# A change to a kernel

A Trainium2 kernel in raw Bass. Each change is traced through the code before it is run; then its result is given, and at the end why.

## The inputs

From the reference program:

~~~python
D_MODEL = 1024
BATCH = 1
SEQ = 1024
DEPTH = 1
DEC_BATCH = 1
DEC_SEQ = 64
PAST_LEN = 2048
CHUNK = 64
MIX_WIDTH = D_MODEL
DN_HEADS = 4
DN_DK = 128
DN_DV = 128
DN_QK = DN_HEADS * DN_DK
DN_WIDTH = DN_HEADS * DN_DV
DN_CONV_CH = 2 * DN_QK + DN_WIDTH
CONV_W = 4
AT_HEADS = 8
AT_DH = 64
AT_WIDTH = AT_HEADS * AT_DH
BAND_CHUNKS = 8
WINDOW = BAND_CHUNKS * CHUNK
BAND = (BAND_CHUNKS + 1) * CHUNK
MAX_REL = 128
N_REL = 2 * MAX_REL + 1
PEER_HEADS = 8
N_KEYS = 128
N_EXPERTS = N_KEYS * N_KEYS
PEER_TOPK = 16
PEER_DKEY = 256
PEER_HALF = PEER_DKEY // 2
PEER_BLOCK = 256
EPS = 1e-6
IN_WIDTH = 3 * AT_WIDTH + DN_CONV_CH + DN_WIDTH + 2 * DN_HEADS
SPLIT_POINTS = [AT_WIDTH, 2 * AT_WIDTH, 3 * AT_WIDTH, 3 * AT_WIDTH + DN_CONV_CH,
                3 * AT_WIDTH + DN_CONV_CH + DN_WIDTH, 3 * AT_WIDTH + DN_CONV_CH + DN_WIDTH + DN_HEADS]
kernel_name = 'hybrid_deltanet_chunkband_peer_step'
_drawn_inputs = setup_inputs
def setup_inputs(seed: int = 0) -> dict:
    key = jax.random.key(seed)
    ks = jax.random.split(key, 24)
    f32 = jnp.float32
    nrm = lambda k, shape, s: jax.random.normal(k, shape, f32) * s
    P = min(WINDOW, PAST_LEN)
    dt = jnp.exp(jax.random.uniform(ks[5], (DEPTH, DN_HEADS), f32, np.log(1e-3), np.log(1e-1)))
    return {
        'x_prompt': nrm(ks[0], (BATCH, SEQ, D_MODEL), 1.0),
        'x_sample': nrm(ks[1], (DEC_BATCH, DEC_SEQ, D_MODEL), 1.0),
        'cache_attn_k': nrm(ks[2], (DEPTH, DEC_BATCH, P, AT_HEADS, AT_DH), 1.0),
        'cache_attn_v': nrm(ks[3], (DEPTH, DEC_BATCH, P, AT_HEADS, AT_DH), 1.0),
        'state_dn_conv': nrm(ks[4], (DEPTH, DEC_BATCH, CONV_W - 1, DN_CONV_CH), 1.0),
        'state_dn': nrm(ks[6], (DEPTH, DEC_BATCH, DN_HEADS, DN_DK, DN_DV), 0.3),
        'ln1': 1.0 + nrm(ks[7], (DEPTH, D_MODEL), 0.02),
        'w_in': nrm(ks[8], (DEPTH, D_MODEL, IN_WIDTH), D_MODEL ** -0.5),
        'conv_w': nrm(ks[9], (DEPTH, CONV_W, DN_CONV_CH), CONV_W ** -0.5),
        'a_log': jnp.log(jax.random.uniform(ks[10], (DEPTH, DN_HEADS), f32, 1.0, 16.0)),
        'dt_bias': dt + jnp.log(-jnp.expm1(-dt)),
        'dn_norm': 1.0 + nrm(ks[11], (DEPTH, DN_DV), 0.02),
        'q_norm': 1.0 + nrm(ks[12], (DEPTH, AT_DH), 0.02),
        'k_norm': 1.0 + nrm(ks[13], (DEPTH, AT_DH), 0.02),
        'rel_bias': nrm(ks[14], (DEPTH, AT_HEADS, N_REL), 0.1),
        'attn_norm': 1.0 + nrm(ks[15], (DEPTH, AT_WIDTH), 0.02),
        'w_out': nrm(ks[16], (DEPTH, MIX_WIDTH, D_MODEL), MIX_WIDTH ** -0.5),
        'ln2': 1.0 + nrm(ks[17], (DEPTH, D_MODEL), 0.02),
        'peer_wq': nrm(ks[18], (DEPTH, D_MODEL, PEER_HEADS * PEER_DKEY), D_MODEL ** -0.5),
        'peer_keys': nrm(ks[19], (DEPTH, PEER_HEADS, 2, N_KEYS, PEER_HALF), PEER_HALF ** -0.5),
        'peer_u': nrm(ks[20], (DEPTH, N_EXPERTS, D_MODEL), D_MODEL ** -0.5),
        'peer_v': nrm(ks[21], (DEPTH, N_EXPERTS, D_MODEL), 0.5),
    }
def setup_inputs(seed=0):
    import zlib
    import numpy as np
    out = dict(_drawn_inputs(seed))
    spreads = {}
    factors = {}
    for name, (base, spread) in spreads.items():
        noise = np.random.default_rng([zlib.crc32(name.encode()), seed]).standard_normal(out[name].shape)
        drawn = base * np.exp(spread * noise) if base else spread * noise
        out[name] = __import__('jax').numpy.asarray(drawn.astype(out[name].dtype))
    for name, factor in factors.items():
        out[name] = (out[name] * factor).astype(out[name].dtype)
    return out
~~~

## The kernel

This version passes the check below. Parts that the changes do not touch are left out, as marked.

~~~python
from contextlib import ExitStack, contextmanager
import numpy as np
import concourse.bass as bass
from concourse import mybir
F32 = mybir.dt.float32
F32R = mybir.dt.float32r
U32 = mybir.dt.uint32
ALU = mybir.AluOpType
ACT = mybir.ActivationFunctionType
AX = mybir.AxisListType
P = 128
D = 1024
# ... lines 13 to 22 left out
H_DN = 4
DK = 128
AT_W = H_AT * DH
DN_W = H_DN * DK
# ... lines 27 to 30 left out
IN_W = 3 * AT_W + CONV_CH + DN_W + 2 * H_DN
C_AK, C_AV, C_DN, C_Z = AT_W, 2 * AT_W, 3 * AT_W, 3 * AT_W + CONV_CH
C_B = C_Z + DN_W
C_A = C_B + H_DN
# ... lines 35 to 41 left out
NK = 128
TOPK = 16
EPS = 1e-6
NEG = -1e30
# ... lines 46 to 52 stand in the diff
DTOK = SEQ - DBASE
GTOK = TOK - DTOK
def rows_of(t):
    return P if t < PT else DEC
class Steps:
    def __init__(self, sem, names):
        self.sem, self.names, self.emitted = sem, list(names), 0
    def at(self, t, name):
        return t * len(self.names) + self.names.index(name) + 1
    def one(self, name):
        assert self.names[self.emitted % len(self.names)] == name, name
        self.emitted += 1
        return 1
# ... lines 66 to 68 left out
def normed_transposed(nc, tag, source, gain, hi, lo, ident_d, eps_d, beside=None, pads=(), keep=None):
# ... lines 70 to 74 left out
    with ExitStack() as ctx:
        def sb(name, shape, dt=F32):
            return ctx.enter_context(nc.sbuf_tensor(f"{tag}_{name}", shape, dt))
        def sem(name):
            return ctx.enter_context(nc.semaphore(f"{tag}_{name}"))
# ... lines 80 to 83 left out
        ident = sb("ident", [P, P])
# ... lines 85 to 89 left out
        act_done = Steps(sem("act_done"), names_act)
        turned = sem("turned")
        dve_done = Steps(sem("dve_done"), names_dve)
# ... lines 93 to 98 left out
        def _(sp):
            sp.dma_start(ident[:, :], ident_d).then_inc(consts, 16)
            sp.dma_start(gain_sb[:, :], gain.to_broadcast([P, D])).then_inc(consts, 16)
# ... lines 102 to 110 left out
            for par in range(2 if keep else 0):
                sp.wait_ge(kept[par], kept_by(NT, par))
# ... lines 113 to 116 left out
            def step(name, *args, **kw):
                nc.scalar.activation(*args, **kw).then_inc(act_done.sem, act_done.one(name))
# ... lines 119 to 159 left out
            def step(name, ins):
                ins.then_inc(dve_done.sem, dve_done.one(name))
# ... lines 162 to 179 left out
def project(nc, I, x_tile, proj, toeplitz, bias, mc):
    w_in = I["w_in"]
    ident_d, eps_d = I["consts"][:, C_IDENT:C_IDENT + P], I["consts"][:, C_EPS:C_EPS + 1]
    with ExitStack() as ctx:
# ... lines 184 to 188 left out
        def sb(name, shape, dt=F32):
            return ctx.enter_context(nc.sbuf_tensor(f"pj_{name}", shape, dt))
        def sem(name):
            return ctx.enter_context(nc.semaphore(f"pj_{name}"))
# ... lines 193 to 203 left out
        def first_high(act):
            nc.scalar.activation(w_hi[:, 0, :, :], w_raw[:, :, :], ACT.Copy).then_inc(w_high, 1)
        def first_low(dve):
            dve.wait_ge(w_high, 1)
            nc.vector.tensor_tensor(w_lo[:, 0, :, :], w_raw[:, :, :], w_hi[:, 0, :, :].bitcast(F32),
                                    ALU.subtract).then_inc(w_low, 1)
# ... lines 210 to 227 left out
        def _(sp):
            def load(cb):
                w = width(cb)
                start = cb * COLS
                sp.dma_start(w_raw[:, :, 0:w], w_view[:, :, bass.ds(start, w)]).then_inc(w_loaded, 16)
# ... lines 233 to 249 left out
        def _(act):
            def body(cb, par):
                if not (isinstance(cb, int) and cb == blocks - 1):
# ... lines 253 to 255 left out
                    nc.scalar.activation(w_hi[:, 1 - par, :, 0:w], w_raw[:, :, 0:w], ACT.Copy).then_inc(w_high, 1)
                w = width(cb)
                for t in range(NT):
                    act.wait_ge(products, cb * NT + t + 1)
                    reach(act, stored[t % RING], (cb * (NT // RING) + t // RING) * 16)
                    nc.scalar.activation(out[:, t % RING, 0:w], psum[:, t % 4, 0:w], ACT.Copy).then_inc(copied, 1)
            each_block(act, body)
        @block.vector
        def _(dve):
            def body(cb, par):
                if not (isinstance(cb, int) and cb == blocks - 1):
                    w = width(cb + 1)
                    dve.wait_ge(w_high, cb + 2)
                    nc.vector.tensor_tensor(w_lo[:, 1 - par, :, 0:w], w_raw[:, :, 0:w],
                                            w_hi[:, 1 - par, :, 0:w].bitcast(F32), ALU.subtract).then_inc(w_low, 1)
# ... lines 271 to 296 left out
def route(nc, hg, hd, wq, keys, ident_d, iota_d, starts_d, sel_i, sel_j, sel_g, eid_u, eid_v, gate_n):
    with ExitStack() as ctx:
        def sb(name, shape, dt=F32):
            return ctx.enter_context(nc.sbuf_tensor(f"rt_{name}", shape, dt))
        def sem(name):
            return ctx.enter_context(nc.semaphore(f"rt_{name}"))
# ... lines 303 to 306 left out
        ident = sb("ident", [P, P])
# ... lines 308 to 335 left out
        top = Steps(sem("top"), ["first8", "rest", "first8_i", "next8", "next8_i"])
        pick_names = ["float", "coded", "rise", "sums", "first8", "rest", "first8_i", "next8", "next8_i", "place_f",
                      "less", "stairs"]
        pick = Steps(sem("pick"), pick_names)
        look = Steps(sem("look"), ["code", "code_i", "start_i", "key_i", "key", "start_f", "second", "hot"])
        final = Steps(sem("final"), ["total", "inv", "gate"])
# ... lines 342 to 345 left out
        def _(sp):
# ... lines 347 to 349 left out
            sp.dma_start(ident[:, :], ident_d).then_inc(consts, 16)
# ... lines 351 to 362 left out
        def _(act):
            act.wait_ge(cleared, 1)
            nc.scalar.preload_act_table_set("exp_and_others")
            def high(hp, h, p):
                act.wait_ge(w_loaded[p], h * 16 + 16)
                reach(act, queried, hp - 1)
                nc.scalar.activation(w_hi[:, p, :, :], w_raw[:, p, :, :], ACT.Copy).then_inc(w_high, 1)
# ... lines 370 to 449 left out
        def _(dve):
# ... lines 451 to 455 left out
            nc.vector.tensor_scalar(starts_nk[:, :], starts[:, :], float(NK), None, ALU.mult).then_inc(cleared, 1)
# ... lines 457 to 469 left out
                def step(name, ins):
                    ins.then_inc(look.sem, 1)
                    dve.wait_ge(look.sem, look.at(h, name))
# ... lines 473 to 484 left out
            def second_keys_of(h):
                dve.wait_ge(looked_up, 2 * h + 2)
                nc.vector.tensor_reduce(chosen[:, 1, :, bass.ds(h * TOPK, TOPK)], hot[:, 1, :, :, :],
                                        AX.X, ALU.add).then_inc(key_sum, 1)
# ... lines 489 to 513 left out
                def step(name, ins, wait=True):
                    ins.then_inc(pick.sem, 1)
                    if wait:
                        dve.wait_ge(pick.sem, pick.at(h, name))
# ... lines 518 to 580 left out
        def _(pool):
            def low(hp, p):
                pool.wait_ge(w_high, hp + 1)
                reach(pool, queried, hp - 1)
                nc.gpsimd.tensor_tensor(w_lo[:, p, :, :], w_raw[:, p, :, :], w_hi[:, p, :, :].bitcast(F32),
                                        ALU.subtract).then_inc(w_low, 1)
            def look_up(h, q, steps, name):
                pool.wait_ge(steps.sem, steps.at(h, name))
                values = rise[:, :, :] if q == 0 else top_f[:, 1, :, :]
                nc.gpsimd.tensor_tensor(hot[:, q, :, :, :], hot[:, q, :, :, :],
                                        values.unsqueeze(2).to_broadcast([P, NT, TOPK, TOPK]),
                                        ALU.mult).then_inc(looked_up, 1)
# ... lines 593 to 613 left out
class FirstExperts:
# ... lines 615 to 620 left out
    def gathered(self, nc, ctx):
        self.ident = ctx.enter_context(nc.sbuf_tensor("ex_ident", [P, P], F32))
        self.spike = ctx.enter_context(nc.sbuf_tensor("ex_spike", [P, 2 * VQ - 1], F32))
        self.h2n = ctx.enter_context(nc.sbuf_tensor("ex_h2n", [P, 2, D], F32))
        self.row_u = ctx.enter_context(nc.sbuf_tensor("ex_row_u", [P, UR, D], F32))
# ... lines 626 to 628 left out
def gate_matrices(nc, sel_i, sel_j, sel_g, iota128_d, gates, u, ahead, u_rows, eid_u, h2_tiles, ident_d, spike_d):
    with ExitStack() as ctx:
        def sb(name, shape, dt=F32):
            return ctx.enter_context(nc.sbuf_tensor(f"gt_{name}", shape, dt))
        def sem(name):
            return ctx.enter_context(nc.semaphore(f"gt_{name}"))
# ... lines 635 to 658 left out
        def _(sp):
# ... lines 660 to 663 left out
            sp.dma_start(ahead.ident[:, :], ident_d).then_inc(ahead.id_loaded, 16)
# ... lines 665 to 675 left out
        def _(dve):
# ... lines 677 to 681 left out
            def body(b, slot, before):
                first = isinstance(b, int) and b == 0
                nc.vector.tensor_scalar(minus_i[:, slot, :], sel_i[:, bass.ds(b * GB + DBASE, GB)], -1.0, None,
                                        ALU.mult).then_inc(negated, 1)
# ... lines 686 to 696 left out
            nc.vector.tensor_tensor(ahead.u_lo[:, :, :, :], ahead.u_raw[:, :, :, :],
                                    ahead.u_hi[:, :, :, :].bitcast(F32), ALU.subtract).then_inc(ahead.u_low, 1)
        @block.gpsimd
        def _(pool):
            def body(b, first):
                for q in range(Q):
# ... lines 703 to 706 left out
                    nc.gpsimd.tensor_tensor(gate_j[:, s:s + 4, :], hot_j[:, s:s + 4, :], spread(sel_g, b, q),
                                            ALU.mult).then_inc(gated, 1)
# ... lines 709 to 734 left out
        def _(act):
            act.wait_ge(consts, 16)
            def body(b, slot, before):
                reach(act, stored[slot], before * 16)
                for q in range(Q):
# ... lines 740 to 753 left out
                    nc.scalar.activation(out[slot][:, :, 4 * q:4 * q + 4],
                                         psum[:, q % 4, :, :].rearrange("p t j -> p j t"), ACT.Copy).then_inc(copied, 1)
            pairs(act, body)
            act.wait_ge(ahead.u_loaded, 16)
            nc.scalar.activation(ahead.u_hi[:, :, :, :], ahead.u_raw[:, :, :, :], ACT.Copy).then_inc(ahead.u_high, 1)
# ... lines 759 to 795 left out
    def put(self, eng, table, time, what, before=False):
# ... lines 797 to 800 left out
def experts(nc, hd, gates, u, v, u_rows, v_rows, x2, h2_tiles, y_rows, ahead, eid_u, eid_v, gate_n):
# ... lines 802 to 807 left out
    with ExitStack() as ctx:
        def sb(name, shape, dt=F32):
            return ctx.enter_context(nc.sbuf_tensor(f"ex_{name}", shape, dt))
        def sem(name):
            return ctx.enter_context(nc.semaphore(f"ex_{name}"))
# ... lines 813 to 819 left out
        ident, spike, row_u, h2n = ahead.ident, ahead.spike, ahead.row_u, ahead.h2n
# ... lines 821 to 846 left out
        with nc.Block() as block:
# ... lines 848 to 903 left out
            def _(act):
                def high(i):
                    act.wait_ge(gated, i + 1)
                    nc.scalar.activation(a_hi[:, i // JG % 2, i % JG, :], act_f[:, i % 2, :], ACT.Copy).then_inc(a_high, 1)
# ... lines 908 to 933 left out
                for s in range(table.steps):
                    if 1 <= s < STEPS:
# ... lines 936 to 938 left out
                        nc.scalar.activation(v_hi[:, :, :], v_raw[:, :, :], ACT.Copy).then_inc(v_high, 1)
# ... lines 940 to 949 left out
                    if s + 1 < GROUPS:
                        act.wait_ge(u_loaded, 16 * (s + 2))
                        act.wait_ge(hidden, JG * (s + 1))
                        nc.scalar.activation(u_hi[:, :, :, :], u_raw[:, :, :, :], ACT.Copy).then_inc(u_high, 1)
                    gathered(s, 3)
            @block.vector
            def _(dve):
                def dot(r):
# ... lines 958 to 963 left out
                    nc.vector.tensor_tensor_reduce(row_u[:, r % UR, :], row_u[:, r % UR, :], h2n[:, n % 2, :], 1.0, 0.0,
                                                   ALU.mult, ALU.add, dots[:, n % 2, r % P:r % P + 1]).then_inc(dotted, 1)
                def gathered(s, place):
                    for r in table.dots.get((s, place), ()):
                        dot(r)
                    for n in table.gates.get((s, place), ()):
# ... lines 970 to 973 left out
                        nc.vector.tensor_tensor(dots[:, n % 2, 0:w], dots[:, n % 2, 0:w], gate_n[:, at:at + w],
                                                ALU.mult).then_inc(g_gated, 1)
                    for n in table.adds.get((s, place), ()):
# ... lines 977 to 979 left out
                        nc.vector.tensor_tensor(xv, xv, psum_g[:, :, :], ALU.add).then_inc(g_added, 1)
                for s in range(table.steps):
                    if 1 <= s < STEPS:
                        dve.wait_ge(v_high, s)
                        nc.vector.tensor_tensor(v_lo[:, :, :], v_raw[:, :, :], v_hi[:, :, :].bitcast(F32),
                                                ALU.subtract).then_inc(v_low, 1)
# ... lines 986 to 988 left out
                    for j in range(JG):
                        i = JG * s + j
                        if s < GROUPS:
                            dve.wait_ge(active, i + 1)
                            by_block = act_f[:, i % 2, :].rearrange("p (b t) -> p b t", t=GB)
                            nc.vector.tensor_tensor(by_block, by_block, gate[:, :, j, :], ALU.mult).then_inc(gated, 1)
                        gathered(s, 1 + 2 * j)
                        if s < GROUPS:
                            dve.wait_ge(a_high, i + 1)
                            nc.vector.tensor_tensor(a_lo[:, s % 2, j, :], act_f[:, i % 2, :],
                                                    a_hi[:, s % 2, j, :].bitcast(F32), ALU.subtract).then_inc(a_low, 1)
                        gathered(s, 2 + 2 * j)
                    if s + 1 < GROUPS:
                        dve.wait_ge(u_high, s + 2)
                        nc.vector.tensor_tensor(u_lo[:, :, :, :], u_raw[:, :, :, :], u_hi[:, :, :, :].bitcast(F32),
                                                ALU.subtract).then_inc(u_low, 1)
                    gathered(s, 5)
                    for d in range(KD):
                        if 1 <= s < STEPS:
# ... lines 1008 to 1013 left out
                            else:
                                ins = nc.vector.tensor_tensor(y[:, d, :], y[:, d, :], psum_v[:, i % VB, :], ALU.add)
# ... lines 1016 to 1019 left out
            def _(pe):
                pe.wait_ge(id_loaded, 32)
                def gathered(s, place):
                    for n in table.turns.get((s, place), ()):
# ... lines 1024 to 1026 left out
                        nc.tensor.transpose(turned_g[:, 0:P], dots[:, n % 2, :], ident[:, :]).then_inc(g_turned, 1)
# ... lines 1028 to 1078 left out
        with nc.Block() as block:
            turned, done = sem("turned"), sem("done")
            stored, x_loaded = [sem(f"stored{i}") for i in range(XR)], [sem(f"x_loaded{i}") for i in range(XR)]
            @block.sync
            def _(sp):
                for n in range(XR):
                    sp.dma_start(x[:, n, :], x2(GT + n)).then_inc(x_loaded[n], 16)
                for n in range(XR):
                    sp.wait_ge(done, n + 1)
# ... lines 1088 to 1093 left out
            def _(pe):
                for t in range(PT - GT):
                    if t >= 2:
                        pe.wait_ge(done, t - 1)
                    for d in range(KD):
                        last = nc.tensor.transpose(banks(t)[:, d // 4, (d % 4) * P:(d % 4 + 1) * P],
                                                   y[:, d, t * P:(t + 1) * P], ident[:, :])
                    last.then_inc(turned, 1)
            @block.vector
            def _(dve):
                for t in range(PT - GT):
                    dve.wait_ge(x_loaded[t], 16)
                    dve.wait_ge(turned, t + 1)
# ... lines 1107 to 1113 stand in the diff
C_IOTA = C_MIX
C_FLIP = C_IOTA + P
C_OUTSIDE = C_FLIP + P
C_STARTS = C_OUTSIDE + BAND
# ... lines 1118 to 1120 left out
def constants():
    i, j = np.arange(P)[:, None], np.arange(P)[None, :]
    out = np.zeros((P, C_END), np.float32)
    out[:, C_IDENT:C_IDENT + P] = i == j
    out[:, C_ONES:C_ONES + P] = 1
    out[:, C_TRI:C_TRI + P] = i <= j
    out[:, C_STRICT:C_STRICT + P] = i < j
# ... lines 1128 to 1137 stand in the diff
    out[:, C_EPS] = EPS
    out[:, C_LNQ] = np.log(DK ** -0.5)
    out[:, C_ONE] = 1
    out[:, C_SPIKE + VQ - 1] = 1
    return out
@contextmanager
def relative_bias_loads(nc, I, toeplitz):
    with ExitStack() as ctx:
        def sem(name):
            return ctx.enter_context(nc.semaphore(f"rb_{name}"))
# ... lines 1148 to 1156 left out
        def loads(pool):
# ... lines 1158 to 1161 left out
            nc.gpsimd.tensor_copy(row[:, 0:far], row[:, far:far + 1].to_broadcast([H_AT, far])).then_inc(filled, 1)
# ... lines 1163 to 1168 left out
        def finish(bias, beside_act, beside_dve):
            with nc.Block() as block:
                block.scalar(beside_act)
                @block.vector
                def _(dve):
                    for n, (h, half) in enumerate(parts):
# ... lines 1175 to 1178 left out
                        nc.vector.tensor_tensor(bias[:, h, cols], psum[:, n % 4, 0:BAND // 2], outside[:, cols],
                                                ALU.add).then_inc(masked, 1)
# ... lines 1181 to 1189 left out
class MixConstants:
    def __init__(self, nc, ctx):
        def sb(name, shape):
            return ctx.enter_context(nc.sbuf_tensor(f"mx_{name}", shape, F32))
        self.nc = nc
        self.cs = sb("consts", [P, C_MIX])
# ... lines 1196 to 1200 left out
    def load(self, pool, I):
        pool.dma_start(self.cs[:, :], I["consts"][:, 0:C_MIX]).then_inc(self.loaded, 16)
        pool.dma_start(self.conv_w[:, :, :], I["conv_w"]).then_inc(self.loaded, 16)
        pool.dma_start(self.cat_gain[:, 0:H_DN], I["attn_norm"]).then_inc(self.loaded, 16)
        for h in range(H_DN):
            with self.nc.allow_non_contiguous_dma("128 numbers, one to a partition"):
                pool.dma_start(self.cat_gain[:, H_DN + h:H_DN + h + 1], I["dn_norm"]).then_inc(self.loaded, 16)
        for half, name in enumerate(("q_norm", "k_norm")):
            pool.dma_start(self.head_gain[:, half * AT_W:(half + 1) * AT_W].rearrange("p (h d) -> p h d", d=DH),
                           I[name].unsqueeze(0).to_broadcast([P, H_AT, DH])).then_inc(self.loaded, 16)
        pool.dma_start(self.dn_small[:, 0, :], I["a_log"].to_broadcast([P, H_DN])).then_inc(self.loaded, 16)
        pool.dma_start(self.dn_small[:, 1, :], I["dt_bias"].to_broadcast([P, H_DN])).then_inc(self.loaded, 16)
        pool.wait_ge(self.loaded, 16 * (7 + H_DN))
def mix(nc, I, proj, x_tile, x2_tile, outs, bias, mc):
    with ExitStack() as ctx:
        dn_small, head_gain = mc.dn_small, mc.head_gain
        setup = ctx.enter_context(nc.semaphore("mx_setup"))
        with nc.Block() as block:
# ... lines 1219 to 1222 left out
            def _(dve):
                nc.vector.tensor_scalar(head_gain[:, 0:AT_W], head_gain[:, 0:AT_W], DH ** -0.5, None,
                                        ALU.mult).then_inc(setup, 1)
                dve.wait_ge(setup, 2)
                nc.vector.tensor_scalar(dn_small[:, 3, :], dn_small[:, 2, :], -1.0, None, ALU.mult).then_inc(setup, 1)
        mix_tiles(nc, I, proj, x_tile, x2_tile, outs, mc.cs, bias, head_gain, mc.conv_w, mc.cat_gain, dn_small)
def interleave(*programs):
    heads = [[next(p), n, p] for n, p in enumerate(programs)]
# ... lines 1231 to 1239 left out
def mix_tiles(nc, I, proj, x_tile, x2_tile, outs, cs, bias, head_gain, conv_w, cat_gain, dn_small):
    ident = cs[:, C_IDENT:C_IDENT + P]
    ones = cs[:, C_ONES:C_ONES + P]
    tri = cs[:, C_TRI:C_TRI + P]
    eps = cs[:, C_EPS:C_EPS + 1]
    lnq = cs[:, C_LNQ:C_LNQ + 1]
    one = cs[:, C_ONE:C_ONE + 1]
    with ExitStack() as ctx:
        def sb(name, shape, dt=F32):
            return ctx.enter_context(nc.sbuf_tensor(f"mx_{name}", shape, dt))
        def sem(name):
            return ctx.enter_context(nc.semaphore(f"mx_{name}"))
# ... lines 1252 to 1261 left out
        small = sb("small", [P, 19, H_DN])
        zs, qT = sb("zs", [P, 2, 4, P]), sb("qT", [P, 2, 4, P])
        kbn, kd, vb = sb("kbn", [P, 2, 4, P]), sb("kd", [P, 2, 4, P]), sb("vb", [P, 2, 4, P])
        qg, AT, QK = sb("qg", [P, 2, 4, P]), sb("AT", [P, 2, 4, P]), sb("QK", [P, 2, 4, P])
# ... lines 1266 to 1272 stand in the diff
        prob = sb("prob", [P, 2, BAND])
        probT = sb("probT", [P, BAND])
        top, ntop, sums, inv = (sb(n, [P, H_AT]) for n in ("top", "ntop", "sums", "inv"))
        ao = sb("ao", [P, AT_W])
        aosq = sb("aosq", [P, AT_W])
        stat = sb("stat", [P, 4])
        cat = sb("cat", [P, D])
        catT = sb("catT", [P, KD, P])
        xt = sb("xt", [P, D])
# ... lines 1282 to 1288 stand in the diff
                                      "sq", "silu", "siluz", "sqln", "rsq", "csq", "qT", "expcol", "dec", "kT",
                                      "lnq", "lnk", "rs"])
        fd = Steps(sem("front_dve"), ["halo", "eb1", "beta", "apre", "aabs", "amax", "sp", "g", "gz"]
                   + [x for n in range(3 * CONV_W) for x in
# ... lines 1293 to 1301 stand in the diff
                                       + ([f"pt{h - 1}"] if 1 <= h <= H_AT else [])])
        aa = Steps(sem("attend_act"), [x for h in range(H_AT + 1) for x in
                                       ([f"ptc{h - 1}"] if h and h - 1 != ON_DVE_PTC else [])
                                       + ([f"exp{h}"] if h < H_AT else [])]
                   + ["aosq", "aoln", "aors", "cat0"])
        ad = Steps(sem("attend_dve"), [f"{a}{h}" for h in range(H_AT) for a in ("sm", "nt")]
                   + ["inv", "ao"])
        ad.names.insert(ad.names.index(f"sm{ON_DVE_PTC + 1}"), f"ptc{ON_DVE_PTC}")
        op, od = Steps(sem("out_pe"), ["catT", "out0", "out1"]), Steps(sem("out_dve"), ["catT", "x2a", "x2b"])
        pj_loaded, vh_loaded = sem("pj_loaded"), sem("vh_loaded")
        x_loaded, x2_stored, kept, k_kept = sem("x_loaded"), sem("x2_stored"), sem("kept"), sem("k_kept")
        pastk_loaded, pastv_loaded = [sem("pastk_loaded0"), sem("pastk_loaded1")], sem("pastv_loaded")
        halo_loaded, state_loaded = sem("halo_loaded"), sem("state_loaded")
        past_turned, past_copied, init = sem("past_turned"), sem("past_copied"), sem("init")
        block = ctx.enter_context(nc.Block())
        def band(t):
# ... lines 1318 to 1326 stand in the diff
        def run_tiles(front, core, attend, finish):
            interleave(front(0))
            for t in range(NT):
                interleave(core(t), attend(t), *([finish(t - 1)] if t else []), *([front(t + 1)] if t + 1 < NT else []))
# ... lines 1331 to 1394 left out
        def _(act):
            def step(steps, name, out, in_, func, **kw):
                nc.scalar.activation(out, in_, func, **kw).then_inc(steps.sem, steps.one(name))
            def front(t):
                par = t % 2
# ... lines 1400 to 1443 left out
                on(act, fp, t, "qT")
                on(act, ap_, t - 2, f"sc{H_AT - 1}")
                step(fa, "qT", qT[:, par, :, :], Z3, ACT.Copy)
# ... lines 1447 to 1451 left out
                on(act, fp, t, "kT")
                step(fa, "kT", kT[:, :, t % KV_RING, :], Z3, ACT.Copy)
                for n, name in enumerate("qk"):
                    yield 25.3 + 2 * n
                    on(act, fp, t, f"norm{name}")
                    step(fa, f"ln{name}", csq[:, 4 * n:4 * n + 4, :], Z3, ACT.Ln, bias=eps)
                on(act, fa, t, "lnk")
# ... lines 1459 to 1464 stand in the diff
                yield 31
                on(act, cp, t, "vn")
                step(ca, "vn", vn[:, :, :], Y3, ACT.Copy)
                yield 33
                on(act, cp, t, "o")
                step(ca, "o", oS[:, :, :], X3, ACT.Copy)
                on(act, ca, t, "o")
                on(act, cd, t - 1, "cat1")
                step(ca, "osq", osq[:, :, :], oS[:, :, :], ACT.Square)
                yield 35
                on(act, cd, t, "oss")
                step(ca, "oln", small[:, OLN, :], small[:, OSS, :], ACT.Ln, scale=1.0 / DK, bias=eps)
                on(act, ca, t, "oln")
                step(ca, "ors", small[:, ORS, :], small[:, OLN, :], ACT.Exp, scale=-0.5)
            def attend(t):
                slots, at = band(t)
                nk = len(slots) * P
                yield 0
                if t == PT:
                    for m in range(PAST_TILES):
                        act.wait_ge(past_turned, m + 1)
                        nc.scalar.activation(kT[:, :, (t - PAST_TILES + m) % KV_RING, :],
                                             SC[:, 512 * (m % 2):512 * (m % 2) + 512].rearrange("p (a n) -> p a n", a=4),
                                             ACT.Copy).then_inc(past_copied, 1)
# ... lines 1489 to 1509 left out
                step(aa, "cat0", cat[:, 0:AT_W], ao[:, :], ACT.Copy, scale=stat[:, 2:3])
# ... lines 1511 to 1513 left out
        def _(dve):
# ... lines 1515 to 1517 left out
            dve.wait_ge(init, 1)
            tt_, ts_ = nc.vector.tensor_tensor, nc.vector.tensor_scalar
            def step(steps, name, ins):
                ins.then_inc(steps.sem, steps.one(name))
# ... lines 1522 to 1529 stand in the diff
                yield 0
                if 0 < t < PT:
                    on(dve, fd, t - 1, "tap23")
                    step(fd, "halo", nc.vector.tensor_copy(cbuf[:, :, 0:HALO], cbuf[:, :, P:P + HALO]))
# ... lines 1534 to 1539 left out
                then(fd, t, "eb1", ts_(small[:, EB1, :], small[:, EB, :], 1.0, None, ALU.add))
                on(dve, fp, t - 1, "brow")
                step(fd, "beta", nc.vector.reciprocal(small[:, BETA, :], small[:, EB1, :]))
                then(fd, t, "apre", tt_(small[:, APRE, :], pj[:, C_A:C_A + H_DN], dn_small[:, 1, :], ALU.add))
                step(fd, "aabs", nc.vector.scalar_tensor_tensor(small[:, AABS, :], small[:, APRE, :], -1.0,
                                                                small[:, APRE, :], ALU.mult, ALU.max))
                then(fd, t, "amax", ts_(small[:, AMAX, :], small[:, APRE, :], 0.0, None, ALU.max))
                on(dve, fa, t, "lnsp")
                then(fd, t, "sp", tt_(small[:, ASP, :], small[:, AMAX, :], small[:, SPL, :], ALU.add))
                then(fd, t, "g", tt_(small[:, G, :], small[:, ASP, :], dn_small[:, 3, :], ALU.mult))
# ... lines 1550 to 1576 left out
                step(fd, "ssq", nc.vector.tensor_reduce(ssq[:, :], wide[:, :].rearrange("p (h d) -> p h d", d=DH),
                                                        AX.X, ALU.add))
                yield 19.1
                on(dve, fa, t, "rsq")
                step(fd, "qkn0", tt_(wide[:, :].rearrange("p (h d) -> p h d", d=DH),
                                     pj[:, 0:2 * AT_W].rearrange("p (h d) -> p h d", d=DH),
                                     rsq[:, :].unsqueeze(2).to_broadcast([P, 16, DH]), ALU.mult))
                yield 21.02
                on(dve, fd, t, "qkn0")
                step(fd, "qkn", tt_(wide[:, :], wide[:, :], head_gain[:, :], ALU.mult))
                yield 21.5
                on(dve, fa, t, "grow")
                for h in range(H_DN):
                    last = ts_(dec[:, h, :], grow[:, h, :], small[:, GCOL, h:h + 1], 0.0, ALU.subtract, ALU.min)
                step(fd, "dif", last)
                step(fd, "glg", tt_(small[:, GLG, :], grow[:, :, P - 1], small[:, GCOL, :], ALU.subtract))
                on(dve, fa, t, "egrow")
                on(dve, cd, t - 2, "S")
                step(fd, "egl", nc.vector.tensor_copy(eglast[:, par, :], qg[:, par, :, P - 1]))
# ... lines 1596 to 1602 stand in the diff
                step(fd, "kscale", tt_(small[:, KSC, :], small[:, BNEG, :], small[:, EGC, :], ALU.mult))
                step(fd, "strict", tt_(AT[:, par, :, :], AT[:, par, :, :],
                                       cs[:, C_STRICT:C_STRICT + P].unsqueeze(1).to_broadcast([P, 4, P]), ALU.mult))
                yield 28.6
                on(dve, fa, t, "rs")
                then(fd, t, "qkd", tt_(qkd[:, :, :], cy[:, 0:8, :], csq[:, :, :], ALU.mult))
                step(fd, "qg", tt_(qg[:, par, :, :], qkd[:, 0:4, :], qg[:, par, :, :], ALU.mult))
                yield 31.5
                on(dve, fp, t, "k")
                for h in range(H_DN):
                    last = ts_(kbn[:, par, h, :], Z3[:, h, :], small[:, KSC, h:h + 1], None, ALU.mult)
                step(fd, "kbn", last)
                for h in range(H_DN):
                    last = ts_(kd[:, par, h, :], Z3[:, h, :], small[:, EKD, h:h + 1], None, ALU.mult)
# ... lines 1617 to 1619 left out
                for h in range(H_DN):
                    last = ts_(vb[:, par, h, :], Z3[:, h, :], small[:, BETA, h:h + 1], None, ALU.mult)
# ... lines 1622 to 1625 left out
                step(fd, "AT", tt_(AT[:, par, :, :], Z3, AT[:, par, :, :], ALU.mult))
                yield 37.2
                on(dve, fp, t, "qk")
                step(fd, "QK", tt_(QK[:, par, :, :], Z3, dec[:, :, :], ALU.mult))
            def core(t):
# ... lines 1631 to 1650 stand in the diff
                yield 35.3
                on(dve, cp, t, "ds")
                for h in range(H_DN):
                    last = nc.vector.scalar_tensor_tensor(S[:, h, :], S[:, h, :], eglast[:, par, h:h + 1],
                                                          Y3[:, h, :], ALU.mult, ALU.add)
                step(cd, "S", last)
                yield 36
                on(dve, ca, t, "ors")
                then(cd, t, "oz", tt_(osq[:, :, :], oS[:, :, :], small[:, ORS, :].unsqueeze(2)
                                      .to_broadcast([P, 4, P]), ALU.mult))
                on(dve, op, t - 1, "catT")
                step(cd, "cat1", tt_(cat[:, AT_W:D].rearrange("p (h n) -> p h n", h=4), osq[:, :, :],
                                     zs[:, par, :, :], ALU.mult))
            def attend(t):
                slots, at = band(t)
                nk = len(slots) * P
# ... lines 1667 to 1701 left out
        def _(pe):
            mm, tr = nc.tensor.matmul, nc.tensor.transpose
            def done(steps, name, ins):
                ins.then_inc(steps.sem, steps.one(name))
            def heads(out, lhs, rhs):
                for h in range(H_DN):
                    last = mm(out[:, h, :], lhs[:, h, :], rhs[:, h, :], start=True, stop=True)
                return last
            def front(t):
# ... lines 1711 to 1747 left out
                for n, name in enumerate("qk"):
# ... lines 1749 to 1751 left out
                    done(fp, f"norm{name}", mm(Zb[:, :], ones, csq[:, 4 * n:4 * n + 4, :]
# ... lines 1753 to 1755 left out
                for h in range(H_DN):
                    last = tr(Z3[:, h, :], qkd[:, 4 + h, :], ident)
                done(fp, "k", last)
                yield 32.3
                on(pe, fd, t, "kd")
                for h in range(H_DN):
                    last = tr(Z3[:, h, :], cy[:, 8 + h, :], ident)
                done(fp, "v", last)
                yield 34.3
                on(pe, fd, t, "vb")
                done(fp, "kk", heads(Z3, qkd[:, 4:8, :], qkd[:, 4:8, :]))
                yield 36.2
                on(pe, fd, t, "AT")
                done(fp, "qk", heads(Z3, qkd[:, 4:8, :], qkd[:, 0:4, :]))
            def core(t):
                par = t % 2
                yield 0
                on(pe, fd, t, "AT")
                on(pe, ca, t - 1, "o")
# ... lines 1775 to 1793 stand in the diff
                on(pe, ca, t, "wT")
                on(pe, cd, t - 1, "S")
                if t == PT:
                    pe.wait_ge(state_loaded, 16)
                for h in range(H_DN):
                    mm(Y3[:, h, :], Z[:, h, :], vb[:, par, h, :], start=True, stop=False)
                    last = mm(Y3[:, h, :], wT[:, h, :], S[:, h, :], start=False, stop=True)
                done(cp, "vn", last)
                yield 32
                on(pe, fd, t, "QK")
                on(pe, ca, t, "vn")
                for h in range(H_DN):
                    mm(X3[:, h, :], qg[:, par, h, :], S[:, h, :], start=True, stop=False)
                    last = mm(X3[:, h, :], QK[:, par, h, :], vn[:, h, :], start=False, stop=True)
                done(cp, "o", last)
                done(cp, "ds", heads(Y3, kd[:, par, :, :], vn))
            def attend(t):
                slots, at = band(t)
                yield 0.5
                if t == PT:
                    on(pe, ad, t - 1, f"sm{H_AT - 1}")
                    for m in range(PAST_TILES):
# ... lines 1816 to 1818 left out
                        for c in range(4):
                            last = tr(SC[:, (m % 2) * 512 + c * P:(m % 2) * 512 + (c + 1) * P],
                                      past_k[:, m % 2, c * P:(c + 1) * P], ident)
# ... lines 1822 to 1824 left out
                on(pe, fa, t, "kT")
                for h in range(H_AT + 2):
                    if h >= 2:
# ... lines 1828 to 1832 left out
                        for n, s in enumerate(slots):
                            last = mm(OB[:, (h - 2) * DH:(h - 1) * DH], probT[:, n * P:(n + 1) * P],
                                      vh[:, s, (h - 2) * DH:(h - 1) * DH], start=(n == 0), stop=(n == len(slots) - 1))
                        done(ap_, f"pv{h - 2}", last)
                    if h < H_AT:
# ... lines 1838 to 1846 stand in the diff
                        on(pe, aa, t, f"exp{h - 1}")
                        if h >= 2:
                            on(pe, ad if h - 2 == ON_DVE_PTC else aa, t, f"ptc{h - 2}")
                        else:
                            on(pe, od, t - 1, "catT")
                        for n in range(len(slots)):
                            last = tr(PTp[:, n * P:(n + 1) * P], prob[:, (h - 1) % 2, n * P:(n + 1) * P], ident)
                        done(ap_, f"pt{h - 1}", last)
            def finish(t):
                yield 1.12
                on(pe, aa, t, "cat0")
                on(pe, cd, t, "cat1")
                for k in range(KD):
                    last = tr(PTp[:, k * P:(k + 1) * P], cat[:, k * P:(k + 1) * P], ident)
                done(op, "catT", last)
                if t == 0:
                    pe.wait_ge(w_loaded, 16)
                for half in range(2):
                    for part in range(2):
                        yield (1.9, 3.1, 4.3, 6.6)[2 * half + part]
                        if not half and not part:
                            on(pe, od, t, "catT")
                        if half and not part:
# ... lines 1870 to 1887 left out
def layer(nc, I, O):
# ... lines 1889 to 1898 left out
    with nc.sbuf_tensor("band_bias", [P, H_AT, BAND], F32) as bias, ExitStack() as ctx:
# ... lines 1900 to 1902 left out
    with ExitStack() as ctx:
        def sb(name, shape, dt=F32):
            return ctx.enter_context(nc.sbuf_tensor(name, shape, dt))
# ... lines 1906 to 1908 left out
        with nc.sbuf_tensor("sel_i", [P, PADTOK], F32, side="right") as sel_i, nc.sbuf_tensor("sel_j", [P, PADTOK], F32, side="right") as sel_j, \
                nc.sbuf_tensor("sel_g", [P, PADTOK], F32, side="right") as sel_g:
            with nc.sbuf_tensor("h2g_hi", [P, KD, GTOK], F32R) as g_hi, \
                    nc.sbuf_tensor("h2g_lo", [P, KD, GTOK], F32R) as g_lo:
                def part(g, d):
# ... lines 1914 to 1950 left out
    I = {k: nc.dram_tensor(f"in_{k}", shape, F32, kind="ExternalInput").ap() for k, shape in IN_SHAPES.items()}
# ... lines 1952 to 1960 left out
~~~

## The check

Each version is built for the chip and then run in the instruction-level simulator with its race detector on. The run must end, and the outputs must be finite and agree with the reference within bounds. A version can fail by a data race, a semaphore race, a deadlock, NaN or inf, wrong values, a read of memory that it has not written, or a refusal by the build. The simulator fills memory that was never written with NaN and refuses most reads of bytes that still belong to an earlier tile. The race detector takes semaphore waits and drains, with what follows from them, as order. Queue order serves between TensorE's matmuls and transposes, except in the row-tile case below; on another engine it does not order a compute instruction's write after an earlier compute instruction's read, whatever the distance. It also counts as data races, when nothing orders them, two engines on one PSUM bank and 32-partition quadrant, reads included; two matmuls from different row tiles of one tiling mode into one bank and quadrant; and two Pool instructions in which different Q7 cores both read or both write the same 16 partitions, the cores being counted from each operand's start partition. A wait on an engine's compute instruction covers its earlier compute instructions. Most reads of SBUF or PSUM bytes last written under another tensor's name are refused, padding included.

## Change 1, to the kernel above

~~~diff
--- before.py
+++ after.py
@@ -46,7 +46,7 @@
 COLS = 450
 TAIL = IN_W % COLS
 FULL_BLOCKS = IN_W // COLS
-LEVELS = 7
+GROW = (2, 8, 32)
 RING = 3
 GT = 4
 DBASE = GT * P
@@ -1107,7 +1107,7 @@
                     xt = x[:, t, :].rearrange("p (a b) -> p a b", a=2)
                     nc.vector.tensor_tensor(xt, xt, banks(t)[:, :, :], ALU.add).then_inc(done, 1)
 C_IDENT, C_ONES, C_TRI, C_STRICT, C_LEVEL = (P * n for n in range(5))
-C_EPS = C_LEVEL + (LEVELS + 1) * P
+C_EPS = C_LEVEL + (2 + len(GROW)) * P
 C_LNQ = C_EPS + 1
 C_ONE = C_LNQ + 1
 C_MIX = C_ONE + 1
@@ -1128,10 +1128,11 @@
     out[:, C_IOTA:C_IOTA + P] = j
     out[:, C_STARTS:C_STARTS + TOPK] = STARTS
     out[:, C_FLIP:C_FLIP + P] = i + j == P - 1
-    for s in range(LEVELS):
-        b = 1 << s
-        out[:, C_LEVEL + s * P:C_LEVEL + (s + 1) * P] = (i // (2 * b) == j // (2 * b)) & (i // b % 2 == 1) & (j // b % 2 == 0)
-    out[:, C_LEVEL + LEVELS * P:C_LEVEL + (LEVELS + 1) * P] = (i // 2 == j // 2) & (j % 2 == 1) & (i % 2 == 0)
+    pair = i // 2 == j // 2
+    out[:, C_LEVEL:C_LEVEL + P] = pair & (i > j)
+    out[:, C_LEVEL + P:C_LEVEL + 2 * P] = pair & (i < j)
+    for n, b in enumerate(GROW):
+        out[:, C_LEVEL + (2 + n) * P:C_LEVEL + (3 + n) * P] = (i // (4 * b) == j // (4 * b)) & (i // b > j // b)
     k = np.arange(BAND)[None, :]
     outside = ((i < CHUNK) & (k >= BAND - CHUNK)) | ((i >= CHUNK) & (k < CHUNK))
     out[:, C_OUTSIDE:C_OUTSIDE + BAND] = np.where(outside, np.float32(NEG), np.float32(0))
@@ -1266,7 +1267,7 @@
         eglast = sb("eglast", [P, 2, H_DN])
         kT = sb("kT", [P, 4, KV_RING, P])
         vh = sb("vh", [P, KV_RING, AT_W])
-        T, Z, W = sb("T", [P, 4, P]), sb("Z", [P, 4, P]), sb("W", [P, 4, P])
+        T, Z, W, V = (sb(n, [P, 4, P]) for n in ("T", "Z", "W", "V"))
         wT, vn, S = sb("wT", [P, 4, P]), sb("vn", [P, 4, P]), sb("S", [P, 4, P])
         oS, osq = sb("oS", [P, 4, P]), sb("osq", [P, 4, P])
         past_k = sb("past_k", [P, 2, AT_W])
@@ -1282,7 +1283,7 @@
         SC, PTp, OB, X, Y, Zb = (ctx.enter_context(nc.psum_tensor(f"mx_bank{n}", [P, w * 512], F32))
                                  for n, w in enumerate((2, 2, 1, 1, 1, 1)))
         X3, Y3, Z3 = (b.ap().rearrange("p (h n) -> p h n", h=4) for b in (X, Y, Zb))
-        lv = list(range(1, LEVELS))
+        last_grow = len(GROW) - 1
         fp = Steps(sem("front_pe"), ["conv0", "conv1", "conv2", "gcol", "grow", "brow", "qT", "kT", "normq", "normk",
                                      "k", "v", "kk", "qk"])
         fa = Steps(sem("front_act"), ["expb", "absexp", "lnsp", "conv0", "conv1", "conv2", "grow", "brow", "egrow",
@@ -1293,9 +1294,11 @@
                       (["gcol"] if n == 5 else []) + [f"tap{n // CONV_W}{n % CONV_W}"]]
                    + ["ssq", "qkn0", "qkn", "dif", "glg", "egl", "decT", "m1", "bneg", "kscale", "strict", "qkd",
                       "qg", "kbn", "kd", "vb", "AT", "QK"])
-        cp = Steps(sem("core_pe"), ["A"] + [f"{a}{s}" for s in lv for a in ("w", "t", "z")[::1 if s < lv[-1] else 2]] + ["wT", "vn", "o", "ds"])
-        ca = Steps(sem("core_act"), ["wT", "vn", "o", "osq", "oln", "ors"])
-        cd = Steps(sem("core_dve"), ["T0", "T", "Z0", "Z"] + [f"{a}{s}" for s in lv for a in ("W", "T", "Z")[::1 if s < lv[-1] else 2]]
+        cp = Steps(sem("core_pe"), ["A"] + [f"{a}{s}" for s in range(len(GROW)) for a in ("r", "v", "vv", "u", "t")
+                                            if a != "t" or s < last_grow] + ["wT", "vn", "o", "ds"])
+        ca = Steps(sem("core_act"), [f"{a}{s}" for s in range(len(GROW)) for a in ("V", "T") if a == "V" or s < last_grow]
+                   + ["wT", "vn", "o", "osq", "oln", "ors"])
+        cd = Steps(sem("core_dve"), ["T0", "T", "Z0", "Z"] + [f"{a}{s}" for s in range(len(GROW)) for a in ("R", "U", "Z")]
                    + ["oss", "S", "oz", "cat1"])
         ap_ = Steps(sem("attend_pe"), [x for h in range(H_AT + 2) for x in
                                        ([f"pv{h - 2}"] if h >= 2 else []) + ([f"sc{h}"] if h < H_AT else [])
@@ -1318,9 +1321,16 @@
             seen = min(t, PAST_TILES) if t < PT else PAST_TILES
             slots = [(t - seen + n) % KV_RING for n in range(seen + 1)]
             return slots, (BAND_TILES - len(slots)) * P
+        def key_runs(slots):
+            runs = []
+            for n, s in enumerate(slots):
+                if runs and runs[-1][1] + runs[-1][2] == s and n != 512 // P:
+                    runs[-1][2] += 1
+                else:
+                    runs.append([n, s, 1])
+            return runs
         def core_tick(s, part):
-            early = {1: (1.7, 2.0, 4.2, 4.35), 2: (7.2, 8.4, 10, 11)}
-            return early[s][part] if s in early else 4 * s + part
+            return 1.7 + 0.94 * (10 * s + part)
         def on(eng, steps, t, name):
             if t >= 0:
                 eng.wait_ge(steps.sem, steps.at(t, name))
@@ -1459,6 +1469,14 @@
                 nc.scalar.activation(csq[:, 0:4, :], csq[:, 0:4, :], ACT.Exp, scale=-0.5, bias=lnq)
                 step(fa, "rs", csq[:, 4:8, :], csq[:, 4:8, :], ACT.Exp, scale=-0.5)
             def core(t):
+                for s in range(len(GROW)):
+                    yield core_tick(s, 3)
+                    on(act, cp, t, f"v{s}")
+                    step(ca, f"V{s}", V[:, :, :], Y3, ACT.Copy)
+                    if s < last_grow:
+                        yield core_tick(s, 9)
+                        on(act, cp, t, f"t{s}")
+                        step(ca, f"T{s}", T[:, :, :], X3, ACT.Copy)
                 yield 29
                 on(act, cp, t, "wT")
                 step(ca, "wT", wT[:, :, :], X3, ACT.Copy)
@@ -1522,8 +1540,8 @@
             def then(steps, t, name, ins):
                 step(steps, name, ins)
                 on(dve, steps, t, name)
-            def level(s):
-                return cs[:, C_LEVEL + s * P:C_LEVEL + (s + 1) * P].unsqueeze(1).to_broadcast([P, 4, P])
+            def within(n):
+                return cs[:, C_LEVEL + n * P:C_LEVEL + (n + 1) * P].unsqueeze(1).to_broadcast([P, 4, P])
             ident4 = ident.unsqueeze(1).to_broadcast([P, 4, P])
             def front(t):
                 par = t % 2
@@ -1596,7 +1614,7 @@
                 yield 23.5
                 on(dve, fa, t, "dec")
                 then(fd, t, "decT", tt_(dec[:, :, :], dec[:, :, :], tri.unsqueeze(1).to_broadcast([P, 4, P]), ALU.mult))
-                on(dve, cp, t - 2, f"w{lv[-1]}")
+                on(dve, cp, t - 2, f"r{last_grow}")
                 then(fd, t, "m1", tt_(AT[:, par, :, :], dec[:, :, :], brow[:, :, :], ALU.mult))
                 yield 25.5
                 then(fd, t, "bneg", ts_(small[:, BNEG, :], small[:, BETA, :], -1.0, None, ALU.mult))
@@ -1631,20 +1649,20 @@
                 par = t % 2
                 yield 1
                 on(dve, cp, t, "A")
-                then(cd, t, "T0", tt_(W[:, :, :], X3, level(0), ALU.mult))
+                then(cd, t, "T0", tt_(W[:, :, :], X3, within(0), ALU.mult))
                 then(cd, t, "T", tt_(T[:, :, :], ident4, W[:, :, :], ALU.subtract))
-                then(cd, t, "Z0", tt_(W[:, :, :], AT[:, par, :, :], level(LEVELS), ALU.mult))
+                then(cd, t, "Z0", tt_(W[:, :, :], AT[:, par, :, :], within(1), ALU.mult))
                 step(cd, "Z", tt_(Z[:, :, :], ident4, W[:, :, :], ALU.subtract))
-                for s in lv:
+                for s in range(len(GROW)):
                     yield core_tick(s, 1)
-                    on(dve, cp, t, f"w{s}")
-                    step(cd, f"W{s}", tt_(W[:, :, :], X3, level(s), ALU.mult))
-                    yield core_tick(s, 3)
-                    if s < lv[-1]:
-                        on(dve, cp, t, f"t{s}")
-                        step(cd, f"T{s}", tt_(T[:, :, :], T[:, :, :], Y3, ALU.subtract))
-                    on(dve, cp, t, f"z{s}")
-                    step(cd, f"Z{s}", tt_(Z[:, :, :], Z[:, :, :], X3, ALU.subtract))
+                    on(dve, cp, t, f"r{s}")
+                    step(cd, f"R{s}", tt_(W[:, :, :], X3, within(2 + s), ALU.mult))
+                    yield core_tick(s, 5)
+                    on(dve, cp, t, f"vv{s}")
+                    step(cd, f"U{s}", tt_(Z[:, :, :], Z[:, :, :], X3, ALU.add))
+                    yield core_tick(s, 7)
+                    on(dve, cp, t, f"u{s}")
+                    step(cd, f"Z{s}", tt_(Z[:, :, :], Z[:, :, :], Y3, ALU.subtract))
                 yield 34
                 on(dve, ca, t, "osq")
                 step(cd, "oss", nc.vector.tensor_reduce(small[:, OSS, :], osq[:, :, :], AX.X, ALU.add))
@@ -1775,19 +1793,31 @@
                 for h in range(H_DN):
                     last = tr(X3[:, h, :], AT[:, par, h, :], ident)
                 done(cp, "A", last)
-                for s in lv:
+                for s in range(len(GROW)):
                     yield core_tick(s, 0)
-                    on(pe, cd, t, "Z" if s == 1 else f"Z{s - 1}")
-                    if s == 1:
+                    if s == 0:
+                        on(pe, cd, t, "Z")
                         on(pe, cd, t - 1, "S")
-                    done(cp, f"w{s}", heads(X3, AT[:, par, :, :], T))
+                    else:
+                        on(pe, ca, t, f"T{s - 1}")
+                    done(cp, f"r{s}", heads(X3, AT[:, par, :, :], T))
                     yield core_tick(s, 2)
-                    on(pe, cd, t, f"W{s}")
-                    if s < lv[-1]:
-                        done(cp, f"t{s}", heads(Y3, Z, W))
-                    done(cp, f"z{s}", heads(X3, W, Z))
+                    on(pe, cd, t, f"R{s}")
+                    done(cp, f"v{s}", heads(Y3, W, Z))
+                    yield core_tick(s, 4)
+                    on(pe, ca, t, f"V{s}")
+                    done(cp, f"vv{s}", heads(X3, W, V))
+                    yield core_tick(s, 6)
+                    on(pe, cd, t, f"U{s}")
+                    done(cp, f"u{s}", heads(Y3, W, Z))
+                    if s < last_grow:
+                        yield core_tick(s, 8)
+                        on(pe, cd, t, f"Z{s}")
+                        for h in range(H_DN):
+                            last = tr(X3[:, h, :], Z[:, h, :], ident)
+                        done(cp, f"t{s}", last)
                 yield 28
-                on(pe, cd, t, f"Z{lv[-1]}")
+                on(pe, cd, t, f"Z{last_grow}")
                 on(pe, fd, t, "vb")
                 done(cp, "wT", heads(X3, kbn[:, par, :, :], Z))
                 yield 30
@@ -1838,9 +1868,9 @@
                         yield 4 * h + 1
                         on(pe, ad, t if h else t - 1, f"sm{(h - 1) % H_AT}")
                         r = slice(DH * (h % 2), DH * (h % 2) + DH)
-                        for n, s in enumerate(slots):
-                            last = mm(SC[:, n * P:(n + 1) * P], qT[r, t % 2, h // 2, :], kT[r, h // 2, s, :],
-                                      start=True, stop=True)
+                        for n, s, m in key_runs(slots):
+                            last = mm(SC[:, n * P:(n + m) * P], qT[r, t % 2, h // 2, :],
+                                      kT[r, h // 2, s:s + m, :].rearrange("p s n -> p (s n)"), start=True, stop=True)
                         done(ap_, f"sc{h}", last)
                     if 1 <= h <= H_AT:
                         yield 4 * h + 1.5
~~~

### Trace

1. Hunks in order.
 - `LEVELS = 7` becomes `GROW = (2, 8, 32)`.
 - `C_EPS` moves to `C_LEVEL + 5 * P` (was 8 * P).
 - `constants()` now writes two pair masks and three grow masks.
 - SBUF tensor `V` [P, 4, P] is added.
 - `lv` becomes `last_grow` = 2.
 - The name lists of `cp`, `ca` and `cd` are rebuilt.
 - `key_runs` is added, and `core_tick` becomes linear.
 - ACT core gains steps `V{s}` (Y3 to V) and `T{s}` (X3 to T).
 - `level` becomes `within`.
 - DVE front waits `r2` of t-2 in place of `w6`.
 - DVE core: R (X3 to W), U (Z += X3), Z (Z -= Y3).
 - PE core: r, v, vv, u and t into X3 and Y3.
 - PE attend: score matmuls are grouped by slot runs into SC.

2. Constants. The masks occupy C_LEVEL + 0..4 in units of P, and `C_EPS` starts at unit 5. `within(0)`, `within(1)` and `within(2 + s)` for s = 0..2 reach exactly units 0..4. `C_MIX` and the later offsets are derived from `C_EPS`. Nothing overlaps. In SBUF, `V` adds 2048 bytes per partition and `consts` shrinks by 3 * 512 = 1536, a net growth of 512 bytes. The total cannot be formed from the printed lines.

3. Does the algebra still give the inverse? `heads` computes lhs.T @ rhs. With T the inverse of the b-blocks and Z = T.T, r = A T, and R keeps the lower off-diagonal b-blocks within 4b. v = R.T Z and vv = R.T R.T Z. U makes Z + R.T² Z, u = R.T Z + R.T³ Z, and Z becomes (I - R.T + R.T² - R.T³) Z. R is nilpotent of order 4 over four blocks, so this is exact. The sizes run 2 to 8, 8 to 32, 32 to 128. T is then the transpose of Z. The values are right if the steps run in the intended order.

4. PSUM X3 and Y3 for s = 0. r0 writes X3 after DVE has taken A (`on(pe, cd, t, "Z")`, value 4). v0 writes Y3 after R0, and the previous tile's Y3 reader is closed by `on(pe, cd, t - 1, "S")`. vv0 writes X3 after `V0`, and R0 has already read X3. u0 writes Y3 after U0, while V0 has already read Y3. t0 writes X3, whose last reader U0 was waited on. The transpose's bank is therefore free.

5. Order of the name lists. `cp` is A, r0, v0, vv0, u0, t0, r1, ..., u2, wT, and the PE emission matches. `ca` is V0, T0, V1, T1, V2, wT, which matches ACT. `cd` is written as
 `["T0", "T", "Z0", "Z"] + [f"{a}{s}" for s in range(len(GROW)) for a in ("R", "U", "Z")]`.
 Expanded with the tail it is T0, T, Z0, Z, R0, U0, Z0, R1, U1, Z1, R2, U2, Z2, oss, S, oz, cat1, which is 17 names. "Z0" stands at positions 3 and 7. In the old version s began at 1, so all names were distinct.

6. Does the duplicate matter? `one` tests `self.names[self.emitted % len(self.names)] == name`, which holds at both positions, so no assertion fires. `at` returns `t * len(self.names) + self.names.index(name) + 1`, and `index` gives the first match. `at(0, "Z0")` is 3, while the grow step Z0 raises the semaphore to 7. For t = 1 the value is 20 in place of 24.

7. Who waits on the later Z0? PE, at s = 0:
 `on(pe, cd, t, f"Z{s}")`, followed by `tr(X3[:, h, :], Z[:, h, :], ident)`.
 The wait is for 3. PE has already waited for U0 (6) before u0, so this wait passes at once. DVE meanwhile runs `on(dve, cp, t, f"u{s}")` and then writes `Z[:, :, :]` in place under Z0. After u0 completes, the DVE write of Z and the PE read of Z in t0 are both free to run.

8. Could another line order them? Between u0 and t0 PE has only `yield core_tick(s, 8)`, which fixes emission order and is no wait. Other generators' PE instructions may land between (attend, finish, front), but a wait that covers this tile's 7 on `cd` is needed. The printed PE waits on `cd` at this time are for tile t-1 (`S`, `cat1`) or for later steps of core(t). A front or attend DVE step emitted after Z0 and waited on by PE before t0 could cover it. Z0 sits at tick 1.7 + 0.94 * 7 = 8.28, t0 at 9.22. For t = 0, attend(0) and front(1) run beside it. Attend PE waits in that gap include `sm{h-1}` at `4 * h + 1` = 9 for h = 2, which is `sm1`. Its DVE tick is in left-out lines; sm1 belongs to scores issued at 5, so it may be before 8.28 in the DVE queue. A left-out front wait could also fall there, so the gap is not proved empty, but no printed line supplies the order.

9. Other uses of the name. `then(cd, t, "Z0", ...)` on DVE waits for 3 after its third increment, which is correct. For s = 1, `Z1` is unique at 10, so t1 is ordered. PE waits `Z2` before wT, also unique.

10. T and V reuse. ACT writes T at `T0` after t0, which follows r0, T's PE reader. DVE rewrites T in tile t+1 after cp `A`, behind r2 of tile t, and PE had waited `T1`. V is rewritten at V1 after v1, which is behind vv0. W is rewritten at R1 after r1, which is behind u0. These close.

11. Front: `r2` is the last PE read of AT in a core, so `on(dve, cp, t - 2, f"r{last_grow}")` closes the rewrite by m1. `S` at s = 0 is kept, and `T{s-1}` closes X3 and T for r1 and r2.

12. `key_runs`. Slots run up to 5 long, and runs break at a ring wrap and at n = 4. The widest run is 4 * 128 = 512 fp32 inside one bank, and n = 4 begins the second bank of SC. The Trainium skill's PSUM page limits one matmul output to one bank of 512 fp32, which this meets. The slice `s:s + m` by P is contiguous in kT, so the merge is legal.

13. Ticks. PE core gives 1.7 ... 26.1 and then 28. ACT gives 4.52 ... 23.3 and then 29. DVE gives 1, 2.64 ... 27.08 and then 34. All rise, and each producer's tick precedes its consumer's. No cycle is seen.

14. Weighing: the mathematics, banks, masks and score runs hold. The one fault is the duplicated "Z0": PE's transpose t0 reads Z with a wait for 3 where 7 is needed, while DVE updates Z. It recurs in every tile, and an incidental wait would have to cover each one. Wrong values may follow from stale Z, but the unordered pair itself is met first. The forecast is a data race on SBUF tensor Z.

Verdict before the run: it fails with a data race (chance of passing: 5 in 100).

### Result

The version failed with a data race.

~~~text
RaceCondition: Single-core race (core 0)
WRITE(mx_Z) without proper synchronization with prior op READ(mx_Z) which is PE instruction #1902, but this WRITE is only synchronized with PE instructions through #1898.
Prior Instruction I-5727 :  PE Matmult wait:S[mx_core_dve]>=3 out=[dt.float32@mx_bank3_set:[[512, 128], [1, 128]]] in=[dt.float32@mx_consts_set:[[1155, 128], [1, 128]], dt.float32@mx_Z_set:[[512, 128], [1, 128]]] start_tensor_calc=True stop_tensor_calc=True is_transpose=True tile_size=(128, 128) tile_position=(0, 0) 
Current Instruction I-3786 : DVE TensorTensor wait:S[mx_core_pe]>=5 out=[dt.float32@mx_Z_set:[[512, 128], [1, 512]]] in=[dt.float32@mx_Z_set:[[512, 128], [1, 512]], dt.float32@mx_bank4_set:[[512, 128], [1, 512]]] op=AluOpType.subtract  update:S[mx_core_dve]++1
~~~

## Trying a fix

Steps 5 to 7 found this: I-5727 is `t0`, waiting `mx_core_dve` >= 3; I-3786 is grow step `Z0`, waiting `mx_core_pe` >= 5, which is `u0`. The setup entry must get its own name, so `at(0, "Z0")` becomes 7.

~~~diff
--- before.py
+++ after.py
@@ -1299,5 +1299,5 @@
         ca = Steps(sem("core_act"), [f"{a}{s}" for s in range(len(GROW)) for a in ("V", "T") if a == "V" or s < last_grow]
                    + ["wT", "vn", "o", "osq", "oln", "ors"])
-        cd = Steps(sem("core_dve"), ["T0", "T", "Z0", "Z"] + [f"{a}{s}" for s in range(len(GROW)) for a in ("R", "U", "Z")]
+        cd = Steps(sem("core_dve"), ["T0", "T", "W0", "Z"] + [f"{a}{s}" for s in range(len(GROW)) for a in ("R", "U", "Z")]
                    + ["oss", "S", "oz", "cat1"])
         ap_ = Steps(sem("attend_pe"), [x for h in range(H_AT + 2) for x in
@@ -1652,5 +1652,5 @@
                 then(cd, t, "T0", tt_(W[:, :, :], X3, within(0), ALU.mult))
                 then(cd, t, "T", tt_(T[:, :, :], ident4, W[:, :, :], ALU.subtract))
-                then(cd, t, "Z0", tt_(W[:, :, :], AT[:, par, :, :], within(1), ALU.mult))
+                then(cd, t, "W0", tt_(W[:, :, :], AT[:, par, :, :], within(1), ALU.mult))
                 step(cd, "Z", tt_(Z[:, :, :], ident4, W[:, :, :], ALU.subtract))
                 for s in range(len(GROW)):
~~~

The setup step still waits for 3, and `t0` now waits for 7, and for 24 in tile 1, after DVE has rewritten Z. The list keeps 17 names, so every other count stands, and no space is added. Grow step `Z0` needs only `u0`, emitted before `t0`, so no cycle appears. What remains is a fault the race hid, or a left-out line naming the setup step; both seem unlikely. Chance of passing: 90 in 100.

The patched version passed the check.

The run confirms that renaming the setup step cures the reported race and that no second failure shows in the check; the patched version was not run on a chip. Every grow step stays, and no lasting order is added beyond what `t0` needs: it gives up only the unsafe overlap of `t0` with the update. `T0` in `ca` and `cd` needs no mending, since the two lists count separate semaphores.

## Why change 1 failed

The check states the rule that decides: semaphore waits and drains, with what follows from them, make order, and a read on PE and a write on DVE have none without them. Before the change the loop began at s = 1, so "Z0" named the setup step alone, and PE's later steps waited for `Z{s-1}`, whose names were unique.

The Trainium skill's architecture overview calls unsynchronised concurrent access to one memory a real hazard, so a chip is at risk too: T could be built from the old or half-updated Z.

The trace in hindsight. Step 5 found the duplicate, and steps 6 and 7 turned it into a wait that was too low. Recounted, the 17 names, 20 in place of 24 for t = 1, the ticks 8.28 and 9.22, and `Z1` at 10 hold.

Step 8 left open whether an unseen wait covered the gap; the result settles that none did for the reported pair. Step 12's "up to 5 long" rests on left-out lines for `PAST_TILES`; the patched version keeps `key_runs` and passes.

To carry over. When the code that generates a list of step names changes, for instance in a loop's start index, expand the list and look for a name that stands in it twice: a lookup by `index` then waits for the first one's count, and a positional assertion does not notice.
